# A change to a kernel

A Trainium2 kernel in raw Bass. Each change is traced through the code before it is run; then its result is given, and at the end why.

## The inputs

From the reference program:

~~~python
D_MODEL = 1024
BATCH = 1
SEQ = 512
DEPTH = 2
CHUNK = 64
Q_BLOCK = 128
HEAD_DIM = 64
HEADS_FOX = 6
HEADS_SB = 5
HEADS_DSA = 5
IDX_HEADS = 8
IDX_DIM = 64
DSA_TOPK_MAX = 256
D_FF = 4 * D_MODEL
PLE_DIM = 256
ROPE_THETA = 10000.0
LN_EPS = 1e-5
N_BRANCH = 3
NEG = -1e30
DEEPNORM_ALPHA = (2 * DEPTH) ** 0.25
DEEPNORM_BETA = (8 * DEPTH) ** -0.25
W_FOX = HEADS_FOX * HEAD_DIM
W_SB = HEADS_SB * HEAD_DIM
W_DSA = HEADS_DSA * HEAD_DIM
IN_SPLITS = (W_FOX, W_FOX, W_FOX, HEADS_FOX,
             W_SB, W_SB, W_SB,
             W_DSA, HEAD_DIM, HEAD_DIM,
             IDX_HEADS * IDX_DIM, IDX_DIM, IDX_HEADS,
             N_BRANCH * D_MODEL)
C_IN = sum(IN_SPLITS)
D_NSA = 512
D_LRU = 512
D_CONV = 512
D_MIX = D_NSA + D_LRU + D_CONV
N_HEADS = D_NSA // HEAD_DIM
N_KV = 2
N_REP = N_HEADS // N_KV
KV_W = N_KV * HEAD_DIM
L_CMP = 32
S_CMP = 16
CMP_HIDDEN = 256
L_SLC = 64
K_SEL = 16
WINDOW = 512
LRU_BLOCKS = 8
LRU_BLOCK_W = D_LRU // LRU_BLOCKS
LRU_CONV = 4
def setup_inputs(seed=0):
    out = dict(first_inputs(seed))
    for name, value in second_inputs(seed + 1).items():
        if name != "x":
            out[name + "_2"] = value
    return out
def setup_inputs(seed=0):
    import zlib
    import numpy as np
    out = dict(_drawn_inputs(seed))
    spreads = {}
    factors = {'b_forget': 2.748,
     'norm_g_2': 3.154,
     'b_gate_2': 22.011,
     'cmp_pos_2': 8.0,
     'lru_b_a_2': 25.983,
     'lru_b_i_2': 8.0,
     'conv_dw_b_2': 5.063,
     'conv_ln_g_2': 8.0,
     'conv_ln_b_2': 8.0,
     'final_g_2': 8.051,
     'lru_conv_b_2': 2.795}
    for name, (base, spread) in spreads.items():
        noise = np.random.default_rng([zlib.crc32(name.encode()), seed]).standard_normal(out[name].shape)
        drawn = base * np.exp(spread * noise) if base else spread * noise
        out[name] = __import__('jax').numpy.asarray(drawn.astype(out[name].dtype))
    for name, factor in factors.items():
        out[name] = (out[name] * factor).astype(out[name].dtype)
    return out
~~~

## The kernel

This version passes the check below. Parts that the changes do not touch are left out, as marked.

~~~python
from contextlib import ExitStack
import math
import numpy as np
import concourse.bass as bass
from concourse import mybir
F32 = mybir.dt.float32
F32R = mybir.dt.float32r
BF16 = mybir.dt.bfloat16
I32 = mybir.dt.int32
ALU = mybir.AluOpType
ACT = mybir.ActivationFunctionType
AX = mybir.AxisListType.X
P = 128
SEQ = 512
D = 1024
KT = D // P
QB = SEQ // P
HD = 64
SLOTS = 4
DEPTH = 2
NEG = -1e30
MARK = -3e38
ALPHA = (2 * DEPTH) ** 0.25
# ... lines 24 to 30 left out
A_UP = A_GATE + 3 * KT
A_OUT = A_UP + KT
A_PLE = A_OUT + KT
A_FFN = A_PLE + 2
A_PG = A_FFN + 64
A_UNITS = A_PG + KT
assert A_UNITS % SLOTS == 0
A_GROUPS = A_UNITS // SLOTS
# ... lines 39 to 52 left out
PA_G1, PA_B1, PA_G2, PA_B2, PA_BF, PA_N = 0, 8, 16, 24, 32, 33
# ... lines 54 to 59 left out
B_OUTL, B_OUTC, B_OUTN = 48, 52, 56
# ... lines 61 to 63 left out
CONV_K, LRU_K = 31, 4
UC_W, UP_W = CONV_K - 1 + SEQ, LRU_K - 1 + SEQ
# ... lines 66 to 68 left out
PB_G, PB_BG, PB_BA, PB_BI, PB_LAM, PB_LCW, PB_LCB = 0, 8, 9, 13, 17, 21, 37
# ... lines 70 to 74 left out
def plan(nc, ctx):
    S = Plan()
    S.nc = nc
    base = -(-nc.sbuf_base // 64) * 64
    def at(name, shape, dt, kb):
        return nc.alloc_sbuf_tensor_at(name, shape, dt, offset=base + int(kb * 1024))
    W = KT * P
    WK = 187.75
    S.raw = [at(f"w_raw{s}", [P, W], F32, 4 * s) for s in range(SLOTS)]
    S.wh = [at(f"w_hi{s}", [P, W], F32R, 16 + 4 * s) for s in range(SLOTS)]
    S.wl = [at(f"w_lo{s}", [P, W], F32R, 32 + 4 * s) for s in range(SLOTS)]
    S.xh = at("x_hi", [P, KT * SEQ], F32R, 48)
    S.xl = at("x_lo", [P, KT * SEQ], F32R, 64)
    S.gates = at("gates", [P, 3 * KT * SEQ], F32, 80)
    S.ml = at("merged_lo", [P, KT * SEQ], F32R, 80)
    S.plep = at("ple_proj", [P, KT * SEQ], F32, 80)
    S.qkv = at("proj", [P, A_NPROJ * SEQ], F32, 96)
    S.t = at("ln_in", [P, KT * SEQ], F32, 96)
    S.yacc = at("ffn_sum", [P, KT * SEQ], F32, 96)
    S.praw = at("p_raw", [P, 2 * SEQ], F32, 112)
    S.ph = at("p_hi", [P, 2 * SEQ], F32R, 116)
    S.pl = at("p_lo", [P, 2 * SEQ], F32R, 120)
    S.r = [at(f"idx_relu{e}", [P, SEQ], F32, 96 + 2 * e) for e in range(2)]
    S.sacc = at("idx_sum", [P, 9 * P], F32, 100)
    S.nz = [at(f"neg_abs{e}", [P, n], F32, kb) for e, n, kb in ((0, 3 * P, WK + 16.5), (1, SEQ, 128))]
    S.score = at("idx_score", [P, 9 * P], F32, 140)
# ... lines 101 to 106 stand in the diff
    S.cos = at("cos", [P, SEQ], F32, 178)
    S.sin = at("sin", [P, SEQ], F32, 180)
    S.con = at("constants", [P, C_N], F32, 182)
    S.ones = at("ones", [P, P], F32, 185.75)
    S.negones = at("neg_ones", [P, P], F32, 186.25)
    S.idb = at("ident_bf", [P, P], BF16, 186.75)
    S.causb = at("causal_bf", [P, P], BF16, 187)
    S.strictb = at("strict_bf", [P, P], BF16, 187.25)
    S.chunkb = at("chunk_bf", [P, P], BF16, 187.5)
    S.wk = [at(f"work{n}", [P, SEQ], F32, WK + 2 * n) for n in range(8)]
    S.sp = at("softplus_sum", [P, 11 * P], F32, WK + 6)
    S.stk_w = at("stick_weights", [P, 10 * P], F32, WK + 11.5)
    S.c = at("log_f_sum", [P, SEQ], F32, WK + 16)
# ... lines 120 to 123 left out
    S.prmA = small("params_a", DEPTH * PA_N)
    S.cur = small("params_cur", PA_N)
    S.nm = [small(f"neg_max{e}", 1) for e in range(4)]
    S.top = [small(f"top8_{b}", 8) for b in range(3)]
    S.tick = small("tick", 32)
    S.eps = small("ln_eps", 1)
    S.res = at("residual", [P, KT * SEQ], F32, 80)
    S.q = at("b_q", [P, 4 * SEQ], F32, 96)
    S.kv = {n: at(f"b_{n}", [P, SEQ], F32, 104 + 2 * i) for i, n in enumerate(("kc", "ks", "kw", "vc", "vs", "vw", "gl"))}
    S.vbd = at("cmp_values", [P, 2 * 4 * HD], F32, 110)
    S.vtok = {"s": at("b_vs_tok", [P, SEQ], F32, 174.75), "w": at("b_vw_tok", [P, SEQ], F32, 112)}
    S.gate = at("b_gate_tok", [P, QB * 3 * B_HEADS], F32, 116)
    S.cm = at("cmp_norm", [P, 2 * QB * B_HEADS], F32, 116.5)
    S.mnh, S.mnl = at("nsa_hi", [P, 4 * SEQ], F32R, 142), at("nsa_lo", [P, 4 * SEQ], F32R, 118)
    S.zl, S.zc, S.zn = (at(f"silu_z_{n}", [P, 4 * SEQ], F32, 118 + 8 * i) for i, n in enumerate(("lru", "conv", "nsa")))
    S.uc = at("glu_out", [P, 4 * UC_W], F32, 142)
    S.cpt = at("cmp_turned", [P, 2 * SEQ], F32, 150.5)
    S.cacc = at("conv_sum", [P, 4 * SEQ], F32, 150.5)
    S.up = at("lru_in", [P, 4 * UP_W], F32, 158.5)
    S.la = at("lru_log_a", [P, 4 * SEQ], F32, 158.5)
    S.xc = at("lru_conv", [P, 4 * SEQ], F32, 166.75)
    S.xch, S.xcl = at("lru_conv_hi", [P, 4 * SEQ], F32R, 142), at("lru_conv_lo", [P, 4 * SEQ], F32R, 158.5)
    S.hkh, S.hkl = (at(f"cmp_hid_k_{n}", [P, 2 * NB2], F32R, 176.75 + d) for n, d in (("hi", 0), ("lo", 0.5)))
    S.kcb = at("cmp_keys", [P, HD], F32, 177.75)
    S.blk = [at(f"cmp_blocks_{n}", [P, 16 * NB2], F32, WK + kb) for kb, n in ((4, "k"), (0, "v"))]
    S.blkl = [at(f"cmp_blocks_{n}_lo", [P, 16 * NB2], F32R, WK + kb) for kb, n in ((4, "k"), (0, "v"))]
    S.blkh = [at(f"cmp_blocks_{n}_hi", [P, 16 * NB2], F32R, kb) for kb, n in ((122, "k"), (118, "v"))]
    S.lri, S.lrt = at("lru_i", [P, 4 * SEQ], F32, 142), at("lru_tmp", [P, 4 * SEQ], F32, 166.75)
    S.lnsq = [S.kv["vc"], S.kv["vw"], S.kv["kc"], S.wk[1]]
    S.lnstd = S.kv["vw"]
    S.unh, S.unl = at("un_hi", [P, 4 * SEQ], F32R, WK + 8), at("un_lo", [P, 4 * SEQ], F32R, 150.5)
    S.hvh, S.hvl = at("cmp_hid_v_hi", [P, SEQ], F32R, WK + 2), at("cmp_hid_v_lo", [P, SEQ], F32R, 104)
    S.pos = at("positions", [P, SEQ], I32, 166.75)
    S.tab = [at(f"angle{n}", [P, SEQ], F32, 118 + 2 * n) for n in range(4)]
    S.prmB = at("params_b", [P, SEQ], F32, WK + 16)
    S.cmask = small("cmp_mask", QB * 32)
    S.curB = small("params_b_cur", PB_N)
    S.lam = [small(f"lam{n}", 4) for n in range(5)]
    S.rg2, S.rs2 = small("gate_inv", 2), small("row_sums", 4)
    S.eps2, S.halfpi, S.tiny = small("rms_eps", 1), small("half_pi", 1), small("tiny", 1)
    S.ps = [nc.alloc_psum_tensor(f"bank{n}", [P, SEQ], F32) for n in range(8)]
    S.X = S.ps[4:]
    S.cmx, S.csum = ([S.X[3][:, 256 + 32 * n + 16 * h:256 + 32 * n + 16 * h + 16] for h in range(2)] for n in range(2))
    def sem(name):
        return ctx.enter_context(nc.semaphore(name))
    def ring(name):
        return [sem(f"{name}{s}") for s in range(SLOTS)]
    S.raw_landed, S.hi_ready, S.lo_ready = ring("raw_landed"), ring("hi_ready"), ring("lo_ready")
    S.unit_done, S.bank_free = ring("unit_done"), ring("bank_free")
    S.sem = sem
    S.con_landed = sem("con_landed")
    S.x_landed = ring("x_landed")
    S.x_ready = sem("x_ready")
    S.scaled = sem("scaled")
    S.rot_ready = sem("rot_ready")
    S.rope_done = sem("rope_done")
    S.vt_ready = sem("vt_ready")
    S.vt_done = sem("vt_done")
    S.logf_in = sem("logf_in")
    S.logf_out = sem("logf_out")
    S.idx_ready = sem("idx_ready")
    S.relu_done = sem("relu_done")
    S.idx_acc = sem("idx_acc")
    S.mask_ready = sem("mask_ready")
    S.fox_staged = sem("fox_staged")
    S.fox_aug = sem("fox_aug")
    S.stk_z = sem("stk_z")
    S.stk_na = sem("stk_na")
    S.stk_ln = sem("stk_ln")
    S.stk_sp = sem("stk_sp")
# ... lines 194 to 196 left out
    S.stk_oev = sem("stk_oev")
    S.ot_ready = sem("ot_ready")
    S.ot_hi = sem("ot_hi")
# ... lines 200 to 206 stand in the diff
    S.ln_d = sem("ln_d")
    S.norm_sq = sem("norm_sq")
    S.norm_var = sem("norm_var")
    S.norm_std = sem("norm_std")
    S.norm_y = sem("norm_y")
    S.norm_hi = sem("norm_hi")
    S.ffn_act = sem("ffn_act")
# ... lines 214 to 220 stand in the diff
    S.tab_ready = sem("tab_ready")
    S.res_ready = sem("res_ready")
# ... lines 223 to 261 left out
    S.first_out, S.first_added = sem("first_out"), sem("first_added")
    S.mc_y = sem("mc_y")
    S.mc_hi = sem("mc_hi")
    S.mc_ready = sem("mc_ready")
# ... lines 266 to 281 left out
        self.o = sem(f"{stage}_out_ready")
        self.out = sem(f"{stage}_out_used")
# ... lines 284 to 296 stand in the diff
    for k in range(KT):
        pe.wait_ge(ready, n0 + k + 1)
        for u in us:
            s = u % SLOTS
            if k == 0:
                pe.wait_ge(S.lo_ready[s], g + 1)
                pe.wait_ge(S.bank_free[s], banks[s] if banks else g + 1)
                if free:
                    free(s)
            pe_tile(S, s, k, S.ps[s][:, :], rh, rl, k, k == 0, k == KT - 1)
            if k == KT - 1:
                S.last.then_inc(S.unit_done[s], 1)
def pe_group(S, pe, u0, g, rh, rl, ready, n0, banks=None, wide=2, free=None):
    pe_side_by_side(S, pe, range(u0, u0 + wide), g, rh, rl, ready, n0, banks, free)
    for u in range(u0 + wide, u0 + SLOTS):
        if free:
            free(u % SLOTS)
        pe_unit(S, pe, u, g, S.ps[u % SLOTS][:, :], rh, rl,
                bank=banks[u % SLOTS] if banks else None).then_inc(S.unit_done[u % SLOTS], 1)
def pe_tile(S, s, w, out, rh, rl, k, first, last, lo=0, hi=P):
    nc = S.nc
    wh, wl = (t[s][lo:hi, w * P:(w + 1) * P] for t in (S.wh, S.wl))
    xh, xl = (t[lo:hi, k * SEQ:(k + 1) * SEQ] if isinstance(k, int) else t[lo:hi, bass.ds(k * SEQ, SEQ)] for t in (rh, rl))
# ... lines 320 to 322 left out
def act_split(S, act, u, g):
    s = u % SLOTS
    act.wait_ge(S.raw_landed[s], 16 * (g + 2))
    S.nc.scalar.activation(S.wh[s][:, :], S.raw[s][:, :], ACT.Copy).then_inc(S.hi_ready[s], 1)
# ... lines 327 to 335 left out
def pool_program(S, pool):
# ... lines 337 to 342 left out
    for L in range(DEPTH):
        first = B_BD // SLOTS
# ... lines 345 to 352 left out
        last = B_OUTL // SLOTS
# ... lines 354 to 540 left out
def stk_pe(S, pe, n0, h0, heads, fill=None):
# ... lines 542 to 561 left out
    for m in range(N):
# ... lines 563 to 565 left out
        bank = stk_bank(S, m)
# ... lines 567 to 601 left out
def stk_dve(S, dve, n0, h0, outs, between=None):
# ... lines 603 to 628 left out
    for m in range(N):
# ... lines 630 to 632 left out
        if between:
            between(m)
# ... lines 635 to 637 left out
        if n == 0 and e > 0:
            output(e - 1)
# ... lines 640 to 686 stand in the diff
    nc = S.nc
    for j in range(KT):
        act.wait_ge(S.norm_y, n0 * KT + j + 1)
        for o in (seq(S.xh, j), S.wk[4 + j % 4][:, :]):
            m = nc.scalar.activation(o, seq(t, j), ACT.Identity, scale=S.cur[:, g + j:g + j + 1], bias=S.cur[:, b + j:b + j + 1])
# ... lines 692 to 730 stand in the diff
        dve.drain()
# ... lines 732 to 736 left out
def gate_fill(S, pe, L, i, first, tiles):
    for x in tiles:
        j, k = divmod(x, KT)
        u = A_GATE + first + j
        s = u % SLOTS
        if k == 0:
            pe.wait_ge(S.lo_ready[s], GA(L, u, i) + 1)
            pe.wait_ge(S.bank_free[(u - 2) % SLOTS], GA(L, u - 2, i) + 2)
        pe_tile(S, s, k, S.ps[u % 2][:, :], S.xh, S.xl, k, k == 0, k == KT - 1)
        if k == KT - 1:
            S.last.then_inc(S.unit_done[s], 1)
def gate_share(S, pe, L, fill, c, calls):
    first, units = fill
# ... lines 750 to 755 left out
def a_tensor(S, pe):
    nc = S.nc
    ident = S.con[:, C_ID:C_ID + P]
    for L in range(DEPTH):
        G = lambda u, i=0: L * A_GROUPS + u // SLOTS + i
# ... lines 761 to 823 left out
        for i in range(2):
            for jj in range(4):
                u = A_UP + jj
                s = u % SLOTS
                pe.wait_ge(S.lo_ready[s], G(u, i) + 1)
                pe.wait_ge(S.bank_free[s], G(u, i) + 1)
                pe.wait_ge(S.merge_x, L * KT + i * 4 + jj + 1)
                XS, XD = S.X[2 * (jj % 2)][:, :], S.X[2 * (jj % 2) + 1][:, :]
                for n, (k, out, first, last, lo, hi) in enumerate((
# ... lines 833 to 837 left out
                    pe_tile(S, s, k, out, S.rh, S.rl, k, first, last, lo, hi)
                if i == 0 and jj == 0:
                    pe.wait_ge(S.ot_done, L * KT + KT)
                for w, x, stop in ((S.wh, S.rh, False), (S.wh, S.rl, False), (S.wl, S.rh, True)):
# ... lines 842 to 850 stand in the diff
            else:
                pe.wait_ge(S.bank_free[(A_PLE + d) % SLOTS], G(A_PLE + d) + 2)
        pe.wait_ge(S.p_ready, L + 1)
        for u in (A_OUT + 6, A_OUT + 7):
            pe.wait_ge(S.bank_free[u % SLOTS], G(u) + 2)
        pe.wait_ge(S.bank_free[(A_PLE + 1) % SLOTS], G(A_PLE + 1) + 1)
        for u in (A_PLE, A_PLE + 1):
            s = u % SLOTS
            pe.wait_ge(S.lo_ready[s], G(u) + 1)
            if u == A_PLE:
                pe.wait_ge(S.bank_free[s], G(u) + 1)
            for o in range(4):
# ... lines 863 to 866 left out
                S.last.then_inc(S.ple_in if o < 3 else S.unit_done[s], 1)
        def ffn_in(q, i, wide=2):
            pe_group(S, pe, A_FFN, G(A_FFN, q * 4 + i), S.xh, S.xl, S.x_ready, L * 2 * KT + KT, wide=wide,
                     free=lambda s: ple_free(1, s))
        def ffn_out(q):
            with pe.Fori(0, 2) as i:
                pe_group(S, pe, A_FFN, G(A_FFN, q * 4 + i + 2), S.rh, S.rl, S.ffn_h, (L * 4 + q) * KT + 2)
# ... lines 874 to 876 left out
        with pe.Fori(1, 4) as q:
# ... lines 878 to 886 stand in the diff
        s = u % SLOTS
        act.wait_ge(S.unit_done[s], g + 1)
        nc.scalar.activation(out, S.ps[u % banks][:, :], func).then_inc(S.bank_free[s], 1)
        act_split(S, act, u, g)
# ... lines 891 to 893 left out
    for L in range(DEPTH):
        G = lambda u, i=0: L * A_GROUPS + u // SLOTS + i
        with act.Fori(0, 6) as i:
            for u in range(SLOTS):
                take(u, G(u, i), cols(S.qkv, i * SLOTS + u), ACT.Copy)
# ... lines 899 to 961 left out
        act.wait_ge(S.stk_oev, L * 5 + 6)
        for n, k in enumerate(OUT_ORDER):
            if k in DSA_TILE:
                act.wait_ge(S.dsa.out, L * 3 + DSA_TILE.index(k) + 1)
            nc.scalar.activation(seq(S.rh, k), otok(S, k), ACT.Copy).then_inc(S.ot_hi, 1)
        with act.Fori(0, 2) as i:
            for jj in range(4):
# ... lines 969 to 973 left out
                act.wait_ge(S.unit_done[u % SLOTS], G(u, i) + 1)
                act_split(S, act, u, G(u, i))
        act.wait_ge(S.merge_done, (L + 1) * KT)
        act.dma_start(S.praw[:, :], T["p"][L]).then_inc(S.p_landed, 16)
        def out_used(x):
            u = A_OUT + x
            act.wait_ge(S.unit_done[u % SLOTS], G(u) + 1)
# ... lines 981 to 992 stand in the diff
            s = (A_PLE + d) % SLOTS
            if o < 3:
                act.wait_ge(S.ple_in, L * 6 + 3 * d + o + 1)
            else:
                act.wait_ge(S.unit_done[s], G(A_PLE + d) + 1)
            nc.scalar.activation(cols(S.plep, 4 * d + o), S.ps[o][:, :], ACT.Copy).then_inc(S.ple_out if o < 3 else S.bank_free[s], 1)
            if o == 3:
                act_split(S, act, A_PLE + d, G(A_PLE + d))
# ... lines 1001 to 1003 left out
        ln_act(S, act, L * 2, S.t, PA_G1, PA_B1, lambda j: [ple_take(d, o) for d, o in ple_share.get(j, ())])
        def ffn(q):
            with act.Fori(0, 2) as i:
                for j in range(SLOTS):
                    u = A_FFN + j
                    s, g = u % SLOTS, G(u, q * 4 + i)
                    act.wait_ge(S.unit_done[s], g + 1)
                    act.wait_ge(S.ffn_h, (L * 4 + q) * KT + i * SLOTS + j + 1)
                    nc.scalar.activation(S.wk[j % 2][:, :], S.ps[s][:, :], ACT.Relu).then_inc(S.bank_free[s], 1)
                    act.drain()
                    nc.scalar.activation(cols(S.rh, i * SLOTS + j), S.wk[j % 2][:, :], ACT.Square).then_inc(S.ffn_act, 1)
                    act_split(S, act, u, g)
            with act.Fori(0, 2) as i:
                for u in range(A_FFN, A_FFN + SLOTS):
                    g = G(u, q * 4 + i + 2)
                    act.wait_ge(S.unit_done[u % SLOTS], g + 1)
                    act_split(S, act, u, g)
        if L == DEPTH - 1:
# ... lines 1022 to 1025 left out
        if L == DEPTH - 1:
            act.wait_ge(S.ang_ready, 1)
            nc.scalar.activation(S.sin[:, :], S.tab[2][:, :], ACT.Sin)
            nc.scalar.activation(S.cos[:, :], S.tab[3][:, :], ACT.Sin, scale=-1.0, bias=S.halfpi[:, :]).then_inc(S.tab_ready, 1)
        ffn(3)
        for x in range(KT):
# ... lines 1032 to 1053 stand in the diff
        sc = S.score[:, SC0[b]:SC0[b] + (b + 1) * P]
        if half == 0:
# ... lines 1056 to 1082 left out
def a_vector(S, dve):
    nc = S.nc
    for L in range(DEPTH):
        G = lambda u, i=0: L * A_GROUPS + u // SLOTS + i
# ... lines 1087 to 1167 left out
        with dve.Fori(0, 2) as i:
            for jj in range(4):
                u = A_UP + jj
                s = u % SLOTS
                dve.wait_ge(S.unit_done[s], G(u, i) + 1)
                dve.wait_ge(S.gate_tanh, L * KT + i * 4 + jj + 1)
                a, b, c = S.wk[3 * (jj % 2)][:, :], S.wk[1][:, :], S.wk[2][:, :]
                nc.vector.scalar_tensor_tensor(out=a, in0=cols(S.gates, i * 4 + jj), scalar=1.0, in1=S.ps[s][:, :],
                                               op0=ALU.add, op1=ALU.mult).then_inc(S.bank_free[s], 1)
# ... lines 1177 to 1179 left out
                m.then_inc(S.merge_x, 1)
# ... lines 1181 to 1185 left out
                mh, ml = cols(S.mh, i * 4 + jj), cols(S.ml, i * 4 + jj)
                nc.vector.tensor_scalar(mh, a, 0.5, None, ALU.mult)
                dve.drain()
                nc.vector.scalar_tensor_tensor(out=ml, in0=a, scalar=0.5, in1=mh.bitcast(F32), op0=ALU.mult,
                                               op1=ALU.subtract).then_inc(S.merge_done, 1)
        dve.wait_ge(S.p_landed, 16 * (L + 1))
# ... lines 1192 to 1209 stand in the diff
        dve.drain()
        nc.vector.scalar_tensor_tensor(out=S.yacc[:, :], in0=S.xl[:, :].bitcast(F32), scalar=ALPHA, in1=S.yacc[:, :],
                                       op0=ALU.mult, op1=ALU.add)
        def ffn(q):
            with dve.Fori(0, 2) as i:
                for j in range(SLOTS):
# ... lines 1216 to 1219 left out
                    nc.vector.tensor_tensor(cols(S.rl, i * SLOTS + j), h, cols(S.rh, i * SLOTS + j).bitcast(F32),
                                            ALU.subtract).then_inc(S.ffn_h, 1)
            with dve.Fori(0, 2) as i:
                for j in range(SLOTS):
                    u = A_FFN + j
                    s = u % SLOTS
                    dve.wait_ge(S.unit_done[s], G(u, q * 4 + i + 2) + 1)
                    y = cols(S.yacc, i * SLOTS + j)
                    nc.vector.tensor_tensor(y, y, S.ps[s][:, :], ALU.add).then_inc(S.bank_free[s], 1)
        with dve.Fori(0, 2) as q:
            ffn(q)
        if L == DEPTH - 1:
# ... lines 1232 to 1234 left out
        for x in range(KT):
            u = A_PG + x
            s = u % SLOTS
# ... lines 1238 to 1249 stand in the diff
def BF(L, u, i=0):
    s = u % SLOTS
    mine = [v for v in B_BANKED if v % SLOTS == s]
    return 1 + DEPTH * A_GROUPS + L * len(mine) + sum(v < u for v in mine) + i
def seq(t, j):
    return t[:, j * SEQ:(j + 1) * SEQ]
def norm(n):
# ... lines 1257 to 1288 stand in the diff
            dve.drain()
def partner(S, u):
    s = u % SLOTS
    return S.ps[s - 2] if u < B_OUTL else S.X[(0, 2, 3, 0)[s]]
def two_outputs_pe(S, pe, L, u, rh, rl, k0, ready=None, n0=0):
    s = u % SLOTS
    pe.wait_ge(S.lo_ready[s], GB(L, u) + 1)
    pe.wait_ge(S.bank_free[s], BF(L, u))
    if u < B_OUTL:
        pe.wait_ge(S.bank_free[s - 2], BF(L, B_OUTL + s - 2))
    if u == B_OUTN + 3:
        pe.wait_ge(S.bank_free[0], BF(L, B_OUTN) + 1)
    for o, bank in ((0, S.ps[s]), (1, partner(S, u))):
        for k in range(4):
            if ready:
                pe.wait_ge(ready, n0 + k + 1)
            pe_tile(S, s, 4 * o + k, bank[:, :], rh, rl, k0 + k, k == 0, k == 3)
    S.last.then_inc(S.unit_done[s], 1)
# ... lines 1307 to 1335 left out
def b_tensor(S, pe):
# ... lines 1337 to 1340 left out
    for L in range(DEPTH):
        def dense(u):
            pe_unit(S, pe, u, GB(L, u), S.ps[u % SLOTS][:, :], S.xh, S.xl,
                    bank=BF(L, u)).then_inc(S.unit_done[u % SLOTS], 1)
# ... lines 1345 to 1483 left out
        pairs_pe(S, pe, S.nsa, L * 64, L * 32, nsa_pairs(S), ident,
                 lambda n, x: out_fill(S, pe, L, n // 16, n % 16 * 2 + x), nsa_ready)
# ... lines 1486 to 1496 stand in the diff
        s = u % SLOTS
        act.wait_ge(S.unit_done[s], GB(L, u, i) + 1)
        nc.scalar.activation(out, S.ps[s][:, :], func, **kw).then_inc(S.bank_free[s], 1)
        act_split(S, act, u, GB(L, u, i))
    def used(L, u, i=0):
# ... lines 1502 to 1508 stand in the diff
        for j in range(SLOTS):
            c = j * UC_W + CONV_K - 1
# ... lines 1511 to 1517 left out
        take(L, B_G, 0, S.kv["gl"][:, :], ACT.Tanh, scale=0.5, bias=S.curB[:, PB_BG:PB_BG + 1])
# ... lines 1519 to 1527 left out
        def hidden(kv, bank):
            nc.scalar.activation(S.wk[0][0:NB2, kv * 256:(kv + 1) * 256], bank[0:NB2, 0:256], ACT.Silu).then_inc(S.hid_act, 1)
# ... lines 1530 to 1559 left out
        for t in range(4):
# ... lines 1561 to 1566 left out
            nc.scalar.activation(seq(S.lri, t), i[:, :], ACT.Tanh, scale=0.5,
                                 bias=S.curB[:, PB_BI + t:PB_BI + t + 1]).then_inc(S.lru_gate, 1)
# ... lines 1569 to 1613 left out
        def nsa_after(n):
            if n and n % 4 == 0:
                i, j = divmod(n // 4 - 1, 4)
                used(L, B_OUTL + j, i)
            if n > 8 and n % 8 == 3:
                mix_hi(n // 8 - 1)
            if n in (0, 2):
                used(L, B_PW2 + n // 2)
            if n in (1, 3):
                for t in range(n - 1, n + 1):
                    act.wait_ge(S.mc_y, L * 4 + t + 1)
                    nc.scalar.activation(seq(S.xh, 4 + t), seq(S.zc, t), ACT.Copy).then_inc(S.mc_hi, 1)
        pairs_act(S, act, S.nsa, L * 64, L * 32, nsa_pairs(S), nsa_after)
        used(L, B_OUTL + 3, 1)
# ... lines 1628 to 1637 stand in the diff
def b_softplus(S, dve, L):
    nc = S.nc
# ... lines 1640 to 1660 left out
def b_vector(S, dve):
# ... lines 1662 to 1664 left out
    for L in range(DEPTH):
# ... lines 1666 to 1731 left out
        for pair in ((0, 1), (2, 3)):
            for k in range(LRU_K):
                for t in pair:
                    src, w, bank = S.up[:, t * UP_W + k:t * UP_W + k + SEQ], col(PB_LCW + t * LRU_K + k), S.X[t % 2][:, :]
# ... lines 1736 to 1847 left out
        def mix_lo(k):
# ... lines 1849 to 1851 left out
            nc.vector.tensor_tensor(seq(S.mnl, k), seq(S.zn, k), seq(S.mnh, k).bitcast(F32), ALU.subtract).then_inc(S.mn_ready, 1)
# ... lines 1853 to 1864 left out
        for j in range(4):
            s = (B_OUTN + j) % SLOTS
            dve.wait_ge(S.unit_done[s], GB(L, B_OUTN + j) + 1)
            nc.vector.tensor_tensor(seq(S.res, 2 * j), seq(S.res, 2 * j), S.ps[s][:, :], ALU.add).then_inc(S.res_ready, 1)
# ... lines 1869 to 1874 stand in the diff
            op0=ALU.mult, op1=ALU.mult).then_inc(S.y_done, 1)
def prime(S, dve, sems):
    for n, sm in enumerate([sm for sm, times in sems for _ in range(times)]):
        S.nc.vector.memset(S.tick[:, n:n + 1], 0.0).then_inc(sm, 1)
def setup_sync(S, sp, T):
# ... lines 1880 to 1883 left out
    for dst, src in ((S.con, T["con"]), (S.cos, T["cos"]), (S.sin, T["sin"]), (S.prmA, T["prm_a"]), (S.cmask, T["cmask"])):
# ... lines 1885 to 1891 stand in the diff
    nc.vector.memset(S.eps2[:, :], RMS_EPS)
    nc.vector.memset(S.halfpi[:, :], math.pi / 2)
    nc.vector.memset(S.tiny[:, :], 1e-30)
    for k in range(KT):
        if k % 2 == 0:
            dve.wait_ge(S.x_landed[k // 2], 16)
        nc.vector.tensor_copy(seq(S.xh, k), seq(S.t, k))
        dve.drain()
        nc.vector.tensor_tensor(seq(S.xl, k), seq(S.t, k), seq(S.xh, k).bitcast(F32), ALU.subtract).then_inc(S.x_ready, 1)
# ... lines 1901 to 1903 left out
def program(nc, T, out):
    with ExitStack() as ctx:
# ... lines 1906 to 1909 left out
        def _(sp):
            setup_sync(S, sp, T)
            sp_stream(S, sp, T["w"], groups)
            for j in range(KT):
                sp.wait_ge(S.y_done, j + 1)
                sp.dma_start(out[:, j * SEQ:(j + 1) * SEQ], seq(S.res, j)).then_inc(S.out_done, 16)
# ... lines 1916 to 2060 left out
~~~

## The check

Each version is built for the chip and then run in the instruction-level simulator with its race detector on. The run must end, and the outputs must be finite and agree with the reference within bounds. A version can fail by a data race, a semaphore race, a deadlock, NaN or inf, wrong values, a read of memory that it has not written, or a refusal by the build. The simulator fills memory that was never written with NaN and refuses most reads of bytes that still belong to an earlier tile.

## Change 1, to the kernel above

~~~diff
--- before.py
+++ after.py
@@ -101,6 +101,7 @@
     S.dmask = at("sparse_mask", [P, 9 * P], BF16, 144.5)
     S.rh = at("rhs_hi", [P, KT * SEQ], F32R, 130)
     S.rl = at("rhs_lo", [P, KT * SEQ], F32R, 146)
+    S.lnoff = at("ln_rest_sum", [P, SEQ], F32, 146)
     S.vt = at("v_tok", [P, QB * A_NVT * P], F32, 148)
     S.otok = at("o_tok", [P, QB * D], F32, 162)
     S.mh = at("merged_hi", [P, KT * SEQ], F32R, 162)
@@ -200,7 +201,9 @@
     S.ot_done = sem("ot_done")
     S.merge_x = sem("merge_x")
     S.merge_done = sem("merge_done")
-    S.t_ready = sem("t_ready")
+    S.ln_sum = sem("ln_sum")
+    S.ln_rest = sem("ln_rest")
+    S.sq_added = sem("sq_added")
     S.ln_mean = sem("ln_mean")
     S.ln_off, S.ln_offsq, S.ln_v = sem("ln_off"), sem("ln_offsq"), sem("ln_v")
     S.ple_in, S.ple_out = sem("ple_in"), sem("ple_out")
@@ -214,7 +217,7 @@
     S.ffn_h = sem("ffn_h")
     S.p_landed = sem("p_landed")
     S.p_ready = sem("p_ready")
-    S.y_ready = sem("y_ready")
+    S.tanh_used = sem("tanh_used")
     S.out_done = sem("out_done")
     S.pb_landed = sem("pb_landed")
     S.ang_ready = sem("ang_ready")
@@ -284,13 +287,15 @@
 def cols(t, j, n=SEQ, w=None):
     w = n if w is None else w
     return t[:, j * n:j * n + w] if isinstance(j, int) else t[:, bass.ds(j * n, w)]
-def pe_unit(S, pe, u, g, out, rh, rl, ready=None, n0=0, bank=None):
+def pe_unit(S, pe, u, g, out, rh, rl, ready=None, n0=0, bank=None, middle=None):
     s = u % SLOTS
     pe.wait_ge(S.lo_ready[s], g + 1)
     pe.wait_ge(S.bank_free[s], g + 1 if bank is None else bank)
     for k in range(KT):
         if ready:
             pe.wait_ge(ready, n0 + k + 1)
+        if middle and k == KT // 2:
+            middle()
         pe_tile(S, s, k, out, rh, rl, k, k == 0, k == KT - 1)
     return S.last
 def pe_side_by_side(S, pe, us, g, rh, rl, ready, n0, banks=None, free=None):
@@ -640,47 +645,51 @@
     output(len(outs) - 1)
 def stk_v(S, col, i):
     return lambda kt: cols2(S.vt, kt * A_NVT * P + col, i, 2 * HD, HD)
-def ln_units_pe(S, pe, n0, t_sem, t0, t, unit):
-    def first_mean(j):
-        pe.wait_ge(t_sem, t0 + j + 1)
-        return S.nc.tensor.matmul(S.X[0][:, :], S.ones[:, :], seq(t, j), start=(j == 0), stop=(j == 3))
+def ln_units_pe(S, pe, n0, t, unit):
+    def first_mean():
+        pe.wait_ge(S.ln_sum, n0 + 1)
+        S.nc.tensor.matmul(S.X[0][:, :], S.ones[:, :], S.wk[0][:, :], start=True, stop=True).then_inc(S.ln_mean, 1)
     for x in range(KT):
-        unit(x)
-        if 1 <= x <= 4:
-            m = first_mean(x - 1)
-            if x == 4:
-                m.then_inc(S.ln_mean, 1)
-        if x == 6:
-            for j in range(4):
-                ln_square_pe(S, pe, n0, j)
-            for j in (4, 5):
-                ln_offset_pe(S, pe, n0, t, j)
-    for j in (4, 5, 6):
-        ln_square_pe(S, pe, n0, j)
-    for j in (6, 7):
-        ln_offset_pe(S, pe, n0, t, j)
-    ln_square_pe(S, pe, n0, 7)
-def ln_square_pe(S, pe, n0, j):
-    pe.wait_ge(S.norm_sq, n0 * KT + j + 1)
-    S.nc.tensor.matmul(S.X[1][:, :], S.ones[:, :], S.wk[j % 4][:, :], start=(j == 0),
-                       stop=(j == KT - 1)).then_inc(S.norm_var, 1)
-def ln_offset_pe(S, pe, n0, t, j):
-    pe.wait_ge(S.ln_d, n0 * KT + j + 1)
-    m = S.nc.tensor.matmul(S.X[2][:, :], S.ones[:, :], seq(t, j), start=(j == 4), stop=(j == KT - 1))
-    if j == KT - 1:
-        m.then_inc(S.ln_off, 1)
+        unit(x, first_mean if x == 4 else None)
+    pe.wait_ge(S.ln_rest, n0 + 1)
+    S.nc.tensor.matmul(S.X[2][:, :], S.ones[:, :], S.lnoff[:, :], start=True, stop=False)
+    squares_pe(S, pe, n0, 6, True)
+    pe.wait_ge(S.ln_d, n0 * KT + KT)
+    S.nc.tensor.matmul(S.X[2][:, :], S.ones[:, :], seq(t, KT - 1), start=False, stop=True).then_inc(S.ln_off, 1)
+    square_pe(S, pe, n0, 7, True)
+def added(n):
+    return 6 * min(n, 2 * DEPTH) + 5 * max(n - 2 * DEPTH - 1, 0)
+def var_count(n):
+    return n + (KT - 1) * (n > 2 * DEPTH)
+def squares_pe(S, pe, n, count, first):
+    pe.wait_ge(S.sq_added, added(n) + count)
+    S.nc.tensor.matmul(S.X[1][:, :], S.ones[:, :], S.wk[0][:, :], start=first, stop=False)
+def square_buffer(S, j):
+    return S.wk[j % 4 if j < 4 else 1 + (j - 4) % 3]
+def square_pe(S, pe, n, j, last):
+    pe.wait_ge(S.norm_sq, n * KT + j + 1)
+    m = S.nc.tensor.matmul(S.X[1][:, :], S.ones[:, :], square_buffer(S, j)[:, :], start=False, stop=last)
+    if last:
+        m.then_inc(S.norm_var, 1)
+def square_wait(S, act, n, j):
+    if j >= 4:
+        act.wait_ge(S.sq_added, added(n) + j - 3)
+def add_square(S, dve, n, j):
+    dve.wait_ge(S.norm_sq, n * KT + j + 1)
+    S.nc.vector.tensor_tensor(S.wk[0][:, :], S.wk[0][:, :], square_buffer(S, j)[:, :], ALU.add).then_inc(S.sq_added, 1)
+    dve.drain()
 def ln_square_act(S, act, n0, t, j):
     act.wait_ge(S.ln_d, n0 * KT + j + 1)
-    if j >= 4:
-        act.wait_ge(S.norm_var, n0 * KT + j - 3)
-    S.nc.scalar.activation(S.wk[j % 4][:, :], seq(t, j), ACT.Square).then_inc(S.norm_sq, 1)
+    square_wait(S, act, n0, j)
+    S.nc.scalar.activation(square_buffer(S, j)[:, :], seq(t, j), ACT.Square).then_inc(S.norm_sq, 1)
+LN_SQUARES = {4: (0, 1, 2, 3), 5: (4, 5), 6: (6,)}
 def ln_root_act(S, act, n0, t):
     S.nc.scalar.preload_act_table_set("natural_log_exp_and_others")
     ln_square_act(S, act, n0, t, 7)
     act.wait_ge(S.ln_off, n0 + 1)
-    S.nc.scalar.activation(S.wk[0][:, :], S.X[2][:, :], ACT.Square).then_inc(S.ln_offsq, 1)
+    S.nc.scalar.activation(S.wk[2][:, :], S.X[2][:, :], ACT.Square).then_inc(S.ln_offsq, 1)
     act.wait_ge(S.ln_v, n0 + 1)
-    S.nc.scalar.activation(S.wk[2][:, :], S.wk[1][:, :], ACT.Ln, bias=S.eps[:, :])
+    S.nc.scalar.activation(S.wk[2][:, :], S.wk[3][:, :], ACT.Ln, bias=S.eps[:, :])
     act.drain()
     S.nc.scalar.activation(S.X[3][:, :], S.wk[2][:, :], ACT.Exp, scale=-0.5).then_inc(S.norm_std, 1)
 def ln_act(S, act, n0, t, g, b, between=None):
@@ -692,39 +701,60 @@
         m.then_inc(S.norm_hi, 1)
         if between:
             between(j)
-def ln_last_act(S, act, n0, t, g, b):
+def ln_last_act(S, act, n0, t, g, b, between):
     for j in range(KT):
         act.wait_ge(S.norm_y, n0 * KT + j + 1)
         if j >= 4:
-            act.wait_ge(S.norm_var, norm(0) * KT + j - 3)
+            act.wait_ge(S.norm_var, var_count(norm(0)) + j - 3)
         scale, bias = S.cur[:, g + j:g + j + 1], S.cur[:, b + j:b + j + 1]
         S.nc.scalar.activation(S.wk[4 + j % 4][:, :], seq(t, j), ACT.Square, scale=scale, bias=bias).then_inc(S.norm_sq, 1)
         S.nc.scalar.activation(seq(S.res, j), seq(t, j), ACT.Identity, scale=scale, bias=bias)
-def ln_less_first_dve(S, dve, n0, t, x):
+        between(j)
+def ln_less_first_dve(S, dve, n0, t, j):
+    if j == 0:
+        dve.wait_ge(S.ln_mean, n0 + 1)
+    S.nc.vector.scalar_tensor_tensor(out=seq(t, j), in0=S.X[0][:, :], scalar=-2.0, in1=seq(t, j), op0=ALU.mult,
+                                     op1=ALU.add).then_inc(S.ln_d, 1)
+def ln_sums_dve(S, dve, n0, t, x):
+    add = lambda out, a, b: S.nc.vector.tensor_tensor(out, a, b, ALU.add)
+    s, off = S.wk[0][:, :], S.lnoff[:, :]
+    if 1 <= x <= 3:
+        m = add(s, seq(t, 0) if x == 1 else s, seq(t, x))
+        if x == 3:
+            m.then_inc(S.ln_sum, 1)
+            for j in range(4):
+                ln_less_first_dve(S, dve, n0, t, j)
     if x == 4:
-        dve.wait_ge(S.ln_mean, n0 + 1)
-    for j in range(0 if x == 4 else x, x + 1):
-        if x >= 4:
-            S.nc.vector.scalar_tensor_tensor(out=seq(t, j), in0=S.X[0][:, :], scalar=-2.0, in1=seq(t, j), op0=ALU.mult,
-                                             op1=ALU.add).then_inc(S.ln_d, 1)
+        ln_less_first_dve(S, dve, n0, t, x)
+    if x in (5, 6):
+        m = add(off, seq(t, 4) if x == 5 else off, seq(t, x))
+        if x == 6:
+            m.then_inc(S.ln_rest, 1)
+    dve.drain()
+def ln_squares_dve(S, dve, n0, x):
+    for j in {4: (1, 2, 3), 5: (4,), 6: (5, 6)}.get(x, ()):
+        add_square(S, dve, n0, j)
 def ln_dve(S, dve, n0, t, last=False):
     nc = S.nc
     tiles = [seq(t, j) for j in range(KT)]
-    dve.wait_ge(S.ln_offsq, n0 + 1)
-    dve.wait_ge(S.norm_var, n0 * KT + KT)
-    nc.vector.tensor_tensor(S.wk[1][:, :], S.X[1][:, :], S.wk[0][:, :], ALU.subtract).then_inc(S.ln_v, 1)
+    AHEAD = 3
     def center(j):
         nc.vector.tensor_tensor(tiles[j], tiles[j], S.X[2][:, :], ALU.subtract)
+    dve.wait_ge(S.ln_offsq, n0 + 1)
     center(0)
+    dve.wait_ge(S.norm_var, var_count(n0 + 1))
+    nc.vector.tensor_tensor(S.wk[3][:, :], S.X[1][:, :], S.wk[2][:, :], ALU.subtract).then_inc(S.ln_v, 1)
+    for j in range(1, AHEAD):
+        center(j)
     dve.wait_ge(S.norm_std, n0 + 1)
     dve.drain()
-    for j in range(KT + 2):
+    for j in range(KT + 1):
         if j < KT:
             nc.vector.tensor_tensor(tiles[j], tiles[j], S.X[3][:, :], ALU.mult).then_inc(S.norm_y, 1)
-        if j + 1 < KT:
-            center(j + 1)
-        if j >= 2 and not last:
-            q = j - 2
+        if AHEAD <= j + AHEAD - 1 < KT and j >= 1:
+            center(j + AHEAD - 1)
+        if j >= 1 and not last:
+            q = j - 1
             dve.wait_ge(S.norm_hi, n0 * KT + q + 1)
             nc.vector.tensor_tensor(seq(S.xl, q), S.wk[4 + q % 4][:, :], seq(S.xh, q).bitcast(F32),
                                     ALU.subtract).then_inc(S.x_ready, 1)
@@ -842,9 +872,10 @@
                     for e, out in enumerate((XS, XD)):
                         m = nc.tensor.matmul(out, w[s][half(e), 5 * P:6 * P], x[half(e), 5 * SEQ:6 * SEQ], start=False, stop=stop)
                 m.then_inc(S.unit_done[s], 1)
-        ln_units_pe(S, pe, L * 2, S.t_ready, L * KT, S.t,
-                    lambda x: pe_unit(S, pe, A_OUT + x, G(A_OUT + x), S.ps[(A_OUT + x) % SLOTS][:, :], S.mh, S.ml,
-                                      None if x else S.merge_done, L * KT).then_inc(S.unit_done[(A_OUT + x) % SLOTS], 1))
+        ln_units_pe(S, pe, L * 2, S.t,
+                    lambda x, middle: pe_unit(S, pe, A_OUT + x, G(A_OUT + x), S.ps[(A_OUT + x) % SLOTS][:, :], S.mh, S.ml,
+                                              None if x else S.merge_done, L * KT,
+                                              middle=middle).then_inc(S.unit_done[(A_OUT + x) % SLOTS], 1))
         def ple_free(d, o):
             if o < 3:
                 pe.wait_ge(S.ple_out, L * 6 + 3 * d + o + 1)
@@ -878,9 +909,9 @@
             with pe.Fori(0, 2) as i:
                 ffn_in(q, i)
             ffn_out(q)
-        ln_units_pe(S, pe, L * 2 + 1, S.y_ready, L * KT + 2, S.yacc,
-                    lambda x: pe_unit(S, pe, A_PG + x, G(A_PG + x), S.ps[(A_PG + x) % SLOTS][:, :], S.xh,
-                                      S.xl).then_inc(S.unit_done[(A_PG + x) % SLOTS], 1))
+        ln_units_pe(S, pe, L * 2 + 1, S.yacc,
+                    lambda x, middle: pe_unit(S, pe, A_PG + x, G(A_PG + x), S.ps[(A_PG + x) % SLOTS][:, :], S.xh, S.xl,
+                                              middle=middle).then_inc(S.unit_done[(A_PG + x) % SLOTS], 1))
 def a_scalar(S, act, T):
     nc = S.nc
     def take(u, g, out, func, banks=SLOTS):
@@ -981,12 +1012,8 @@
             act_split(S, act, u, G(u))
         for x in range(7):
             out_used(x)
-            if x == 5:
-                for j in range(4):
-                    ln_square_act(S, act, L * 2, S.t, j)
-            if x == 6:
-                for j in range(4, 7):
-                    ln_square_act(S, act, L * 2, S.t, j)
+            for j in LN_SQUARES.get(x, ()):
+                ln_square_act(S, act, L * 2, S.t, j)
         ln_root_act(S, act, L * 2, S.t)
         out_used(7)
         def ple_take(d, o):
@@ -1032,22 +1059,18 @@
             u = A_PG + x
             s, g = u % SLOTS, G(u)
             act.wait_ge(S.unit_done[s], g + 1)
-            act.wait_ge(S.y_ready, L * KT + x + 1)
+            act.wait_ge(S.tanh_used, L * KT + x + 1)
             nc.scalar.activation(S.wk[4 + x % 2][:, :], S.ps[s][:, :], ACT.Tanh, scale=0.5).then_inc(S.bank_free[s], 1)
             if x < KT - 1:
                 act_split(S, act, u, g)
-            if x == 5:
-                for j in range(4):
-                    ln_square_act(S, act, L * 2 + 1, S.yacc, j)
-            if x == 6:
-                for j in range(4, 7):
-                    ln_square_act(S, act, L * 2 + 1, S.yacc, j)
+            for j in LN_SQUARES.get(x, ()):
+                ln_square_act(S, act, L * 2 + 1, S.yacc, j)
         ln_root_act(S, act, L * 2 + 1, S.yacc)
-        act_split(S, act, A_PG + 7, G(A_PG + 7))
+        last_split = lambda j: j == 2 and act_split(S, act, A_PG + 7, G(A_PG + 7))
         if L < DEPTH - 1:
-            ln_act(S, act, L * 2 + 1, S.yacc, PA_G2, PA_B2)
+            ln_act(S, act, L * 2 + 1, S.yacc, PA_G2, PA_B2, last_split)
         else:
-            ln_last_act(S, act, L * 2 + 1, S.yacc, PA_G2, PA_B2)
+            ln_last_act(S, act, L * 2 + 1, S.yacc, PA_G2, PA_B2, last_split)
 def top_round(S, dve, half):
     nc = S.nc
     for b in range(1, QB):
@@ -1192,18 +1215,33 @@
         nc.vector.tensor_copy(S.ph[:, :], S.praw[:, :])
         dve.drain()
         nc.vector.tensor_tensor(S.pl[:, :], S.praw[:, :], S.ph[:, :].bitcast(F32), ALU.subtract).then_inc(S.p_ready, 1)
+        def shifted(x):
+            h = S.wk[4 + x % 2][:, :]
+            nc.vector.scalar_tensor_tensor(out=h, in0=S.X[0][:, :], scalar=-2.0 / ALPHA, in1=seq(S.xl, x).bitcast(F32),
+                                           op0=ALU.mult, op1=ALU.add)
+            dve.drain()
+            nc.vector.tensor_tensor(h, h, seq(S.xh, x).bitcast(F32), ALU.add)
         for x in range(KT):
             u = A_OUT + x
             s = u % SLOTS
             dve.wait_ge(S.unit_done[s], G(u) + 1)
             t = seq(S.t, x)
-            nc.vector.scalar_tensor_tensor(out=t, in0=seq(S.xh, x).bitcast(F32), scalar=ALPHA,
-                                           in1=S.ps[s][:, :], op0=ALU.mult, op1=ALU.add).then_inc(S.bank_free[s], 1)
-            dve.drain()
-            nc.vector.scalar_tensor_tensor(out=t, in0=seq(S.xl, x).bitcast(F32), scalar=ALPHA,
-                                           in1=t, op0=ALU.mult, op1=ALU.add).then_inc(S.t_ready, 1)
-            dve.drain()
-            ln_less_first_dve(S, dve, L * 2, S.t, x)
+            if x <= 4:
+                nc.vector.scalar_tensor_tensor(out=t, in0=seq(S.xh, x).bitcast(F32), scalar=ALPHA,
+                                               in1=S.ps[s][:, :], op0=ALU.mult, op1=ALU.add).then_inc(S.bank_free[s], 1)
+                dve.drain()
+                nc.vector.scalar_tensor_tensor(out=t, in0=seq(S.xl, x).bitcast(F32), scalar=ALPHA,
+                                               in1=t, op0=ALU.mult, op1=ALU.add)
+                dve.drain()
+            else:
+                nc.vector.scalar_tensor_tensor(out=t, in0=S.wk[4 + x % 2][:, :], scalar=ALPHA, in1=S.ps[s][:, :],
+                                               op0=ALU.mult, op1=ALU.add).then_inc(S.ln_d, 1)
+                dve.drain()
+                free_bank(S, dve, u)
+            ln_sums_dve(S, dve, L * 2, S.t, x)
+            if 4 <= x < KT - 1:
+                shifted(x + 1)
+            ln_squares_dve(S, dve, L * 2, x)
         ln_dve(S, dve, L * 2, S.t)
         dve.drain()
         nc.vector.tensor_scalar(S.yacc[:, :], S.xh[:, :].bitcast(F32), ALPHA, None, ALU.mult)
@@ -1238,12 +1276,17 @@
             dve.wait_ge(S.bank_free[s], G(u) + 2)
             a, y = S.wk[6 + x % 2][:, :], seq(S.yacc, x)
             nc.vector.scalar_tensor_tensor(out=a, in0=S.wk[4 + x % 2][:, :], scalar=1.0, in1=seq(S.plep, x),
-                                           op0=ALU.add, op1=ALU.mult)
+                                           op0=ALU.add, op1=ALU.mult).then_inc(S.tanh_used, 1)
             dve.drain()
-            nc.vector.scalar_tensor_tensor(out=y, in0=a, scalar=0.5, in1=y, op0=ALU.mult,
-                                           op1=ALU.add).then_inc(S.y_ready, 1)
+            m = nc.vector.scalar_tensor_tensor(out=y, in0=a, scalar=0.5, in1=y, op0=ALU.mult, op1=ALU.add)
+            if x > 4:
+                m.then_inc(S.ln_d, 1)
             dve.drain()
-            ln_less_first_dve(S, dve, L * 2 + 1, S.yacc, x)
+            ln_sums_dve(S, dve, L * 2 + 1, S.yacc, x)
+            if 4 <= x < KT - 1:
+                nxt = seq(S.yacc, x + 1)
+                nc.vector.scalar_tensor_tensor(out=nxt, in0=S.X[0][:, :], scalar=-2.0, in1=nxt, op0=ALU.mult, op1=ALU.add)
+            ln_squares_dve(S, dve, L * 2 + 1, x)
         ln_dve(S, dve, L * 2 + 1, S.yacc, L == DEPTH - 1)
 def GB(L, u, i=0):
     return DEPTH * A_GROUPS + L * B_GROUPS + u // SLOTS + i
@@ -1257,32 +1300,32 @@
     return 2 * DEPTH + n
 def rms_pe(S, pe, n0, j):
     pe.wait_ge(S.norm_sq, norm(n0) * KT + j + 1)
-    S.nc.tensor.matmul(S.X[1][:, :], S.ones[:, :], S.wk[j % 4 + (0 if n0 else 4)][:, :], start=(j == 0),
+    S.nc.tensor.matmul(S.X[1][:, :], S.ones[:, :], S.wk[4 + j % 4][:, :], start=(j == 0),
                        stop=(j == KT - 1)).then_inc(S.norm_var, 1)
 def rms_square(S, act, n0, j):
     act.wait_ge(S.res_ready, (n0 - 1) * KT + j + 1)
-    if j >= 4:
-        act.wait_ge(S.norm_var, norm(n0) * KT + j - 3)
-    S.nc.scalar.activation(S.wk[j % 4][:, :], seq(S.res, j), ACT.Square).then_inc(S.norm_sq, 1)
+    square_wait(S, act, norm(n0), j)
+    S.nc.scalar.activation(square_buffer(S, j)[:, :], seq(S.res, j), ACT.Square).then_inc(S.norm_sq, 1)
 def rms_root(S, act, n0):
-    act.wait_ge(S.norm_var, norm(n0) * KT + KT)
+    act.wait_ge(S.norm_var, var_count(norm(n0) + 1))
     S.nc.scalar.activation(S.wk[2][:, :], S.X[1][:, :], ACT.Ln, bias=S.eps2[:, :])
     act.drain()
     S.nc.scalar.activation(S.X[2][:, :], S.wk[2][:, :], ACT.Exp, scale=-0.5).then_inc(S.norm_std, 1)
-def rms_act(S, act, n0):
+def rms_act(S, act, n0, between):
     rms_root(S, act, n0)
     for j in range(KT):
         act.wait_ge(S.norm_y, norm(n0) * KT + j + 1)
         S.nc.scalar.activation(seq(S.xh, j), S.wk[4 + j % 4][:, :], ACT.Copy).then_inc(S.norm_hi, 1)
+        between(j)
 def rms_dve(S, dve, n0):
     nc = S.nc
     dve.wait_ge(S.norm_std, norm(n0) + 1)
-    for j in range(KT + 2):
+    for j in range(KT + 1):
         if j < KT:
             nc.vector.scalar_tensor_tensor(out=S.wk[4 + j % 4][:, :], in0=seq(S.res, j), scalar=S.curB[:, PB_G + j:PB_G + j + 1],
                                            in1=S.X[2][:, :], op0=ALU.mult, op1=ALU.mult).then_inc(S.norm_y, 1)
-        if j >= 2:
-            q = j - 2
+        if j >= 1:
+            q = j - 1
             dve.wait_ge(S.norm_hi, (norm(n0) - 1) * KT + q + 1)
             nc.vector.tensor_tensor(seq(S.xl, q), S.wk[4 + q % 4][:, :], seq(S.xh, q).bitcast(F32),
                                     ALU.subtract).then_inc(S.x_ready, 1)
@@ -1486,11 +1529,9 @@
         pe.wait_ge(S.first_added, L * 8 + 9)
         for j in range(4):
             two_outputs_pe(S, pe, L, B_OUTN + j, S.mnh, S.mnl, 0, None if j else S.mn_ready, L * 4)
-            for x in range(2 * j - 2, 2 * j):
-                if x >= 0:
-                    rms_pe(S, pe, L + 1, x)
-        rms_pe(S, pe, L + 1, KT - 2)
-        rms_pe(S, pe, L + 1, KT - 1)
+        squares_pe(S, pe, norm(L + 1), 5, True)
+        square_pe(S, pe, norm(L + 1), 6, False)
+        square_pe(S, pe, norm(L + 1), 7, True)
 def b_scalar(S, act, T):
     nc = S.nc
     def take(L, u, i, out, func, **kw):
@@ -1502,7 +1543,7 @@
         act.wait_ge(S.unit_done[u % SLOTS], GB(L, u, i) + 1)
         act_split(S, act, u, GB(L, u, i))
     for L in range(DEPTH):
-        rms_act(S, act, L)
+        rms_act(S, act, L, lambda j: j == 2 and L and used(L - 1, B_OUTN + 3))
         act.wait_ge(S.x_ready, KT * (1 + 2 * DEPTH) + L * KT)
         act.wait_ge(S.lam_in, L + 1)
         nc.scalar.activation(S.lam[0][:, :], S.lam[0][:, :], ACT.Exp).then_inc(S.lam_out, 1)
@@ -1628,10 +1669,12 @@
         mix_hi(3)
         nc.scalar.preload_act_table_set("natural_log_exp_and_others")
         for j in range(4):
-            used(L, B_OUTN + j)
+            if j < 3:
+                used(L, B_OUTN + j)
             for x in (2 * j, 2 * j + 1):
                 rms_square(S, act, L + 1, x)
     rms_root(S, act, DEPTH)
+    used(DEPTH - 1, B_OUTN + 3)
 def free_bank(S, dve, u):
     s = u % SLOTS
     S.nc.vector.memset(S.tick[:, 24 + s:25 + s], 0.0).then_inc(S.bank_free[s], 1)
@@ -1869,6 +1912,8 @@
             nc.vector.tensor_tensor(seq(S.res, 2 * j + 1), seq(S.res, 2 * j + 1), partner(S, B_OUTN + j)[:, :],
                                     ALU.add).then_inc(S.res_ready, 1)
             free_bank(S, dve, B_OUTN + j)
+            for x in ((1,), (2, 3), (4, 5), ())[j]:
+                add_square(S, dve, norm(L + 1), x)
     dve.wait_ge(S.norm_std, norm(DEPTH) + 1)
     for j in range(KT):
         stt(out=seq(S.res, j), in0=seq(S.res, j), scalar=S.prmB[:, PB_FINAL + j:PB_FINAL + j + 1], in1=S.X[2][:, :],
@@ -1885,7 +1930,7 @@
         sp.dma_start(dst[:, :], src).then_inc(S.con_landed, 16)
 def setup_vector(S, dve):
     nc = S.nc
-    prime(S, dve, [(b, 1) for b in S.bank_free] + [(S.stk_oev, 1), (S.first_added, 1), (S.mc_ready, 1), (S.merge_x, 2), (S.ffn_h, 2), (S.y_ready, 2)])
+    prime(S, dve, [(b, 1) for b in S.bank_free] + [(S.stk_oev, 1), (S.first_added, 1), (S.mc_ready, 1), (S.merge_x, 2), (S.ffn_h, 2), (S.tanh_used, 2)])
     nc.vector.memset(S.ones[:, :], 1.0 / D)
     nc.vector.memset(S.negones[:, :], -1.0)
     nc.vector.memset(S.eps[:, :], LN_EPS)
~~~

### Trace

1. Hunks in order.
- `S.lnoff`: new F32 [P,512] at 146–148 KiB, over tile 0 of `S.rl`.
- Semaphores: `t_ready` becomes `ln_sum`, `ln_rest`, `sq_added`; `y_ready` becomes `tanh_used`.
- `pe_unit`: `middle()` hook at k=4.
- `ln_units_pe` and helpers: DVE sums feed X[0], X[1], X[2]; new counts `added`, `var_count`; root uses wk2, wk3.
- `ln_last_act`, `ln_sums_dve`, `ln_squares_dve`, `ln_dve`: new sums, AHEAD=3, lag 1.
- `a_tensor`, `a_scalar`: new calls, `LN_SQUARES`, last split deferred.
- `a_vector`: `shifted` in wk4/wk5, `free_bank`, new `ln_d` sources.
- rms functions: `square_buffer`, lag 1, `add_square` in `b_vector`, deferred `used`.
- `prime`: `tanh_used` twice.

2. Do the counts agree?
- `sq_added`: j=1..6 per LN gives 6; norm 4 none; norms 5, 6 give 5. added(4)=24, added(5)=24, added(6)=29, matching.
- `norm_var`: one per LN, so var_count(n0+1)=n0+1 up to 4; norm 4 adds 8, total 12=var_count(5); then 13, 14.
- `ln_last_act` waits 4+j-3, met by `rms_pe` j-4.
- `ln_d` per LN: four at x=3, one at x=4, three at x=5..7: 8, in tile order.
- `tanh_used`: ACT waits L*8+x+1 against a prime of 2, so the read of tile x-2 in the same buffer has finished.
- `bank_free` in OUT: one per x, via `free_bank` for x>4.
All totals match.

3. Is there a wait cycle in LN? DVE at x=3 increments `ln_sum`, then waits `ln_mean`. PE in unit 4 needs `bank_free` from x=0 and a split done earlier, then `first_mean` at k=4 waits `ln_sum`; DVE x=3 needs only unit 3. DVE x=4 waits `norm_sq` for j=1..3; ACT squares them after `out_used(4)`, needing unit 4 and `ln_d`≤4. ACT x=5: j=4 needs `ln_d` 5 and `sq_added` 1; j=5 needs `ln_d` 6 (DVE x=5's first op) and `sq_added` 2. j=6 needs `ln_d` 7, incremented at DVE x=6 ahead of its adds. j=7 needs `ln_d` 8 and `sq_added` 4. In PG, the tanh for x=6 follows square 5, which waits on DVE x=5, itself needing only tanh 5. PE's tail waits `ln_rest`, `sq_added` 6, `ln_d` 8, `norm_sq` 8, none depending on the tail. No cycle forms.

4. Square buffers: j=0..7 map to wk0,1,2,3,1,2,3,1. Square j≥4 waits add j-3, the last reader of that buffer. `add_square` drains after each add, and its wait on `norm_sq` j+1 covers square 0. Square 0 overwrites wk0, the mean sum; `ln_d` 1 follows `ln_mean`, which rides on the matmul reading wk0. `ln_root_act` writes wk2 after `ln_off`, which follows PE's wait on `sq_added` 6; add 5 was the last reader. DVE writes wk3 after its own drained add 6. Ln writes wk2 after `ln_v`, carried by the DVE read of wk2. Each reuse has its semaphore.

5. PSUM banks. X[2]: ACT reads it, increments `ln_offsq`; DVE's `center(0)` comes after that wait, so no overlap. X[0]: DVE reads after `ln_mean`; after OUT, the next write waits a later `ln_sum`. X[1]: read after `norm_var`; the Trainium skill (TensorE: Matmul & The Clock Gate) states matmuls complete in program order, so the last increment covers the group. X[2] and X[1] groups interleave in different banks. X[3] is written after `ln_v` and read after `norm_std`.

6. Values. `ones`=1/1024, so X0=Σ(first 512)/1024 and -2·X0 removes that mean. `shifted`: ALPHA·(xh+xl-2X0/ALPHA)+ps equals the old tile. In PG, the shift on `nxt` precedes `0.5a+y` with a `dve.drain()` between. X2 sums tiles 4..6 and tile 7. Centres: 0,1,2 early, then j+2 for j=1..5 gives 3..7, once each. Variance is unchanged.

7. Same-engine neighbours on DVE. The Trainium skill (VectorE: DVE Perf Modes) warns that a back-to-back read after write needs a semaphore or similar. At x=3 the add reads t3, and `ln_less_first` j=0..3 overwrite t0..t3 after `ln_mean`, which descends from that add. `center(j+2)` and its multiply at j+2: the drain at line 731 sits in the `not last` branch or the loop body; lines 732–736 are left out. For `last`, the old lag was one trip and the new lag is two, so any ordering is no tighter. `shifted(5)` writes wk5 at x=4, read at x=5 after drained adds; x=5 drains its read before `shifted(7)` reuses wk5. `shifted(x+1)` reads xh; ACT rewrites it after `norm_y`. `free_bank` memsets of tick[24+s] are apart by drains.

8. `lnoff` aliases `rl` tile 0. First write is DVE x=5, before the read under `ln_rest`. In OUT, PE's reads of `rl` (UP units) precede `unit_done` of OUT 5; in PG likewise for `ffn_out`. After OUT, the next `rl` write follows `ffn_act`, which descends from PE work after the `lnoff` matmul. 146–148 clears `mh` (162) and `vt` (148); `dmask` is dead by then. Operand type: an F32 matmul on an F32 name. Other aliased pairs such as `S.yacc`/`S.t` carry no extra legality question here; how the verifier treats F32 writes over F32R bytes, the Trainium skill does not say.

9. Removed waits. Old `y_ready` also told ACT that `y` x-2 was done; ACT reads `y` only under `ln_d`. wk6/7 are DVE-only in that loop. First DVE write of wk0 (x=1): the merge used wk0 on DVE, drained since; in PG, ACT's Relu/Square use of wk0 precedes `bank_free` for tanh in queue order, and `ffn_h` waits follow `ffn_act` in lines left out. PG tanh at x=0,1 in wk4/5: `tanh_used` L*8+1, +2 were met earlier; the previous DVE readers (xl subtracts) are ordered through `x_ready` and `unit_done`.

10. Part B. DVE trip j: two residual adds, `free_bank`, then add x needs square x, which ACT issues after `used(j)` and `res_ready` 2j+2. Square 4 waits add 1, 5 waits add 2, 6 waits add 3, 7 waits add 4; buffers match step 4. PE unit OUTN+3 needs `bank_free[0]`, given before the add. The X[1] start matmul waits `sq_added` 5; partners use X0, X2, X3, so X1 is free. `rms_root` writes wk2 after `norm_var`, following add 5. X[2] Exp write follows DVE's partner read via `res_ready`. `rms_pe` now serves only norm 4 with wk4..7.

11. Deferred splits. `used(L-1,B_OUTN+3)` and the PG split move to j=2 of the following norm. The next group starts side by side on its first slots, and slot 3's `lo_ready` comes later; ACT reaches j=2 from `norm_y`, while the `norm_hi` increments for DVE's lag-1 waits are issued before `between`. Who makes `lo` is left out (lines 327–335). `hi_ready` count per slot is unchanged, including the final `used`.

12. No certain fault was found. The riskiest new accesses are the F32 `lnoff` writes over `rl`, closed by `unit_done` and `pe.wait_ge(S.ln_rest, n0 + 1)`, and wk0 reuse, closed by `act.wait_ge(S.ln_d, …)`. A residual race in unprinted stages remains possible. The forecast is a pass.

Verdict before the run: it passes the check (chance of passing: 72 in 100).

### Result

The version passed the check. It also gave the right result on a Trainium2 chip.

## Why change 1 passed

A near version failed with a data race:

~~~text
PsumBankConflict: PSUM bank conflict (core 0): Activation READ(bank6) and the earlier DVE READ(bank6) both use PSUM bank 6, partitions 0-31, and nothing orders them: the earlier instruction is DVE instruction #521 and engine Activation is only synchronized with DVE instructions through #519.
Prior Instruction I-14982 : DVE TensorTensor wait:S[ln_off]>=1 out=[dt.float32@ln_in_67_set:[[4096, 128], [1, 512]]] in=[dt.float32@ln_in_67_set:[[4096, 128], [1, 512]], dt.float32@bank6_set:[[512, 128], [1, 512]]] op=AluOpType.subtract 
[cut]
~~~

From that version to this one:

~~~diff
--- before.py
+++ after.py
@@ -741,7 +741,6 @@
     def center(j):
         nc.vector.tensor_tensor(tiles[j], tiles[j], S.X[2][:, :], ALU.subtract)
-    dve.wait_ge(S.ln_off, n0 + 1)
+    dve.wait_ge(S.ln_offsq, n0 + 1)
     center(0)
-    dve.wait_ge(S.ln_offsq, n0 + 1)
     dve.wait_ge(S.norm_var, var_count(n0 + 1))
     nc.vector.tensor_tensor(S.wk[3][:, :], S.X[1][:, :], S.wk[2][:, :], ALU.subtract).then_inc(S.ln_v, 1)
~~~

The tightest place is PSUM bank `S.X[2]`, which is `S.ps[6]` since `S.X = S.ps[4:]`. The change lifts `center(0)` to the top of `ln_dve`, next to ACT's first read of the same bank, `activation(S.wk[2][:, :], S.X[2][:, :], ACT.Square).then_inc(S.ln_offsq, 1)`. The deciding rule is in the Trainium skill (PSUM — Partial Sum Buffer): two engines on one bank and quadrant at once collide, read against read included, and colliding readers mostly get wrong data. The line that keeps it right is `dve.wait_ge(S.ln_offsq, n0 + 1)` ahead of `center(0)`; the increment rides on ACT's read, which itself follows `ln_off`.

The near version put `dve.wait_ge(S.ln_off, n0 + 1)` there and moved the `ln_offsq` wait below `center(0)`. Both engines were then released by `ln_off` alone. The message names I-14982, a DVE subtract with `wait:S[ln_off]>=1` on `ln_in` and `bank6`, which is `center(0)`; the Activation read of `bank6` is cut off and is likely that Square. Message and skill page agree. In the original kernel `center(0)` also stood behind the `ln_offsq` wait. The near version on a chip: not run.

The trace in hindsight. Step 5 decided it: DVE's `center(0)` comes after the `ln_offsq` wait, the order that the near version lost.

Step 3's "none depending on the tail" is true. `ln_d` 8 comes from DVE x=7, which waits `unit_done` of unit 7; `norm_sq` 8 needs `ln_d` 8. These depend on PE's units, which precede the tail, so that wording holds; the counts of step 2 recount as 24, 24, 29 and 12, 13, 14. 

Steps 7, 9 and 11 rested on left-out lines; step 8 left F32 writes over F32R `S.rl` open. The build accepted that alias, and the checker and chip runs showed no fault there.

To carry over. When a change moves a PSUM read earlier, list every other engine that reads or writes the same bank and check that one access is ordered after the other, as by a semaphore on it. Two readers that both wait only on the producing matmul are not ordered with each other.
